# A change to a kernel

A Trainium2 kernel in raw Bass. Each change is traced through the code before it is run; then its result is given, and at the end why.

## The inputs

From the reference program:

~~~python
D_MODEL = 1024
BATCH = 1
SEQ = 512
DEPTH = 2
CHUNK = 64
Q_BLOCK = 128
DSA_Q_BLOCK = 64
ROPE_THETA = 10000.0
HEAD_DIM = 64
LN_EPS = 1e-5
DIFF_HEADS = 4
DIFF_V_DIM = 2 * HEAD_DIM
DSA_HEADS = 8
IDX_HEADS = 4
DSA_TOPK_MAX = 256
IDX_W_SCALE = (IDX_HEADS * HEAD_DIM) ** -0.5
FOX_HEADS = 8
N_BRANCH = 3
BRANCH_WIDTH = 512
N_EXPERTS = 32
N_GROUPS = 4
EXPERTS_PER_GROUP = N_EXPERTS // N_GROUPS
TOP_K = 2
D_EXPERT = 512
MOE_BLOCK = 128
DEEPNORM_ALPHA = (2 * DEPTH) ** 0.25
DEEPNORM_BETA = (8 * DEPTH) ** -0.25
DIFF_QK_WIDTH = DIFF_HEADS * 2 * HEAD_DIM
DIFF_V_WIDTH = DIFF_HEADS * DIFF_V_DIM
DSA_WIDTH = DSA_HEADS * HEAD_DIM
IDX_Q_WIDTH = IDX_HEADS * HEAD_DIM
FOX_WIDTH = FOX_HEADS * HEAD_DIM
IN_SPLITS = (DIFF_QK_WIDTH, DIFF_QK_WIDTH, DIFF_V_WIDTH,
             DSA_WIDTH, DSA_WIDTH, DSA_WIDTH,
             IDX_Q_WIDTH, HEAD_DIM, IDX_HEADS,
             FOX_WIDTH, FOX_WIDTH, FOX_WIDTH, FOX_HEADS,
             N_BRANCH * D_MODEL)
def setup_inputs(seed: int = 0) -> dict:
    key = jax.random.key(seed)
    ks = jax.random.split(key, 20)
    def nrm(k, shape, scale):
        return jax.random.normal(k, shape, jnp.float32) * scale
    x = nrm(ks[0], (BATCH, SEQ, D_MODEL), 1.0)
    offset = jax.random.randint(ks[1], (BATCH, 1), 0, SEQ, dtype=jnp.int32)
    positions = offset + jnp.arange(SEQ, dtype=jnp.int32)[None, :]
    return {
        'x': x,
        'positions': positions,
        'ln_in_g': 1.0 + nrm(ks[2], (D_MODEL,), 0.02),
        'ln_in_b': nrm(ks[3], (D_MODEL,), 0.02),
        'w_in': nrm(ks[4], (DEPTH, D_MODEL, IN_WIDTH), D_MODEL ** -0.5),
        'b_forget': 3.0 + nrm(ks[5], (DEPTH, FOX_HEADS), 0.5),
        'diff_lam': nrm(ks[6], (DEPTH, 4, HEAD_DIM), 0.1),
        'diff_norm_g': 1.0 + nrm(ks[7], (DEPTH, DIFF_V_DIM), 0.02),
        'w_br': nrm(ks[8], (DEPTH, N_BRANCH, BRANCH_WIDTH, D_MODEL),
                    BRANCH_WIDTH ** -0.5 * DEEPNORM_BETA),
        'w_o': nrm(ks[9], (DEPTH, D_MODEL, D_MODEL), D_MODEL ** -0.5 * DEEPNORM_BETA),
        'ln1_g': 1.0 + nrm(ks[10], (DEPTH, D_MODEL), 0.02),
        'ln1_b': nrm(ks[11], (DEPTH, D_MODEL), 0.02),
        'w_router': nrm(ks[12], (D_MODEL, N_EXPERTS), D_MODEL ** -0.5),
        'b_router': nrm(ks[13], (N_EXPERTS,), 0.01),
        'w_gate': nrm(ks[14], (DEPTH, N_EXPERTS, D_MODEL, D_EXPERT), D_MODEL ** -0.5),
        'w_up': nrm(ks[15], (DEPTH, N_EXPERTS, D_MODEL, D_EXPERT), D_MODEL ** -0.5),
        'w_down': nrm(ks[16], (DEPTH, N_EXPERTS, D_EXPERT, D_MODEL),
                      D_EXPERT ** -0.5 * DEEPNORM_BETA),
        'ln2_g': 1.0 + nrm(ks[17], (DEPTH, D_MODEL), 0.02),
        'ln2_b': nrm(ks[18], (DEPTH, D_MODEL), 0.02),
    }
def setup_inputs(seed=0):
    import zlib
    import numpy as np
    out = dict(_drawn_inputs(seed))
    spreads = {}
    factors = {'diff_norm_g': 3.552}
    for name, (base, spread) in spreads.items():
        noise = np.random.default_rng([zlib.crc32(name.encode()), seed]).standard_normal(out[name].shape)
        drawn = base * np.exp(spread * noise) if base else spread * noise
        out[name] = __import__('jax').numpy.asarray(drawn.astype(out[name].dtype))
    for name, factor in factors.items():
        out[name] = (out[name] * factor).astype(out[name].dtype)
    return out
~~~

## The kernel

This version passes the check below. Parts that the changes do not touch are left out, as marked.

~~~python
import math
from contextlib import ExitStack
import numpy as np
import concourse.bass as bass
from concourse import mybir
ALU = mybir.AluOpType
ACT = mybir.ActivationFunctionType
AX = mybir.AxisListType
F32 = mybir.dt.float32
BF16 = mybir.dt.bfloat16
I32 = mybir.dt.int32
F32R = mybir.dt.float32r
U32 = mybir.dt.uint32
P = 128
T = 512
NT = T // P
D = 1024
KD = D // P
DEPTH = 2
# ... lines 20 to 40 left out
PAIRS = 4
NSTEP = PAIRS * NT
Q_ORDER = (0, 3, 1, 2)
CAP = 64
NOV = (2 * T - 1) // CAP
OVQ = (T - 1) // CAP
NBLK = NEXP + NOV
# ... lines 48 to 53 stand in the diff
UNIT = PIECE // 4
# ... lines 55 to 59 left out
    def __init__(self, book, name, sem, turns=NTURN):
        self.book, self.sem, self.turns = book, sem, turns
# ... lines 62 to 64 left out
        book.live[name] = self.n
    def tick(self, key=None, by=1):
        s = self.book.scope
        self.n[s] += by
        if key is not None:
            self.marks[key] = (s, self.n[s])
        return by
# ... lines 72 to 85 left out
    def at(self, key, l=0, i=NTURN - 1):
        s, n = self.marks.get(key, ("pre", 0))
        return self.value(s, n, l, i)
# ... lines 89 to 94 left out
        self.totals, self.marks, self.live, self.where, self.scope = {}, {}, {}, {}, "pre"
# ... lines 96 to 99 left out
class Bank:
    def __init__(self, book, b, tensor, full, read):
        self.t = tensor
        self.full = Signal(book, f"bank{b}", full)
        self.read = read
def trunk(nc, book, ins, out):
# ... lines 106 to 111 left out
    with ExitStack() as ctx:
        def sb(name, shape, dt=F32):
            return ctx.enter_context(nc.sbuf_tensor(name, shape, dt))
        def signal(name, turns=NTURN):
            return Signal(book, name, ctx.enter_context(nc.semaphore(name)), turns)
# ... lines 117 to 122 stand in the diff
        hT_hi, hT_lo = sb("hT_hi", [P, KD, T], F32R), sb("hT_lo", [P, KD, T], F32R)
        w_hi, w_lo = sb("w_hi", [P, 2, UNIT], F32R), sb("w_lo", [P, 2, UNIT], F32R)
        ring = sb("ring", [P, RING, PIECE])
# ... lines 126 to 137 left out
        br = sb("br", [P, NEXP])
# ... lines 139 to 147 left out
        scr = sb("scr", [P, 18176])
        qT = scr[:, 0:2048].rearrange("p (b t) -> p b t", t=T)
        kT = scr[:, 2048:4096].rearrange("p (b t) -> p b t", t=T)
        v = scr[:, 4096:6144].rearrange("p (b t) -> p b t", t=T)
        yT = scr[:, 6144:10240].rearrange("p (b t) -> p b t", t=T)
        iqT = scr[:, 6144:7168].rearrange("p (b t) -> p b t", t=T)
        ikT = scr[:, 7168:7680]
        oT = scr[:, 10240:12288].rearrange("p (b t) -> p b t", t=T)
# ... lines 156 to 162 stand in the diff
        relu = [scr[:, 14336:14848], scr[:, 14848:15360]]
        ffx, ffe = scr[0:8, 15360:15872], scr[0:8, 15872:16384]
        lamv = scr[:, 7680:7936].rearrange("p (a d) -> p a d", d=HD)
        score3 = sb("score3", [P, T])
# ... lines 167 to 196 left out
        both = scr[:, RT + 816:RT + 880].bitcast(BF16).rearrange("p (t e) -> p t e", e=NEXP)
# ... lines 198 to 222 left out
        idle = ctx.enter_context(nc.semaphore("idle"))
# ... lines 224 to 229 left out
        land = [signal(f"land{s}", NTURN - 1) for s in range(XRING)]
# ... lines 231 to 252 left out
        p_ready = signal("p_ready")
# ... lines 254 to 259 stand in the diff
        scattered = signal("scattered")
# ... lines 261 to 280 left out
        pieces = ["idx"]
# ... lines 282 to 288 stand in the diff
            return slots[slot].rearrange("p (k c) -> p k c", k=k0)
        IDX_W, IWT, FFT = 424, 32, 64
        idx_cols = ring[:, in_slot["idx"], 0:KD * IDX_W].rearrange("p (k c) -> p k c", c=IDX_W)
        units = [(name, q) for name in pieces if name[1:] != "br" and name[:2] != "wo" for q in range(4)]
        unit_no = {unit: n for n, unit in enumerate(units)}
# ... lines 294 to 311 left out
        def wait_unit_used(eng, name, q, l):
# ... lines 313 to 315 left out
            else:
                b = book.where.get(key, 0)
                eng.wait_ge(bank[b].full.sem, bank[b].full.at(key, l))
        last_reader = {"wo0": ("m", NT - 1, 1), "wo1": ("m", NT - 1, 1)}
# ... lines 320 to 326 stand in the diff
            return Q_ORDER[n % NT]
        def tok(t):
            return slice(t * P, (t + 1) * P)
        with nc.Block() as block:
            def over_load(sp, one, j, b):
                sp.wait_ge(over_y.sem, over_y.value("over", 0, 0, b))
                alone(sp)
                e = sp.value_load(sched[0:1, bass.ds(j + 1, 1)], min_val=0, max_val=NEXP - 1)
                for s, w in enumerate((w_gate, w_up, w_down)):
                    src = w[one, bass.ds(e, 1)].rearrange("o q p c -> p (o q c)")
                    sp.dma_start(ring[:, s, :], src).then_inc(over_w.sem, over_w.tick(by=16))
                sp.wait_ge(over_y.sem, over_y.value("over", 1, 0, b))
                alone(sp)
            def alone(eng):
                eng.sem_inc(idle, 1)
# ... lines 342 to 345 left out
            def overflow(eng, l, body):
# ... lines 347 to 349 left out
                before = eng.snap(blocks_before[eng.engine], min_val=0, max_val=NOV * DEPTH)
# ... lines 351 to 358 left out
            def _(sp):
                book.scope = "pre"
                sp.dma_start(r1.bitcast(I32), positions[0].partition_broadcast(P)).then_inc(
                    pos_land.sem, pos_land.tick("all", 16))
                sp.dma_start(cf[:, :], c_f32).then_inc(pos_land.sem, pos_land.tick("all", 16))
                sp.dma_start(h[:, :, :], x[0].rearrange("(t p) d -> p t d", p=P)).then_inc(
                    x_land.sem, x_land.tick("all", 16))
                for src, dst in ((c_bf16, cb[:, :]),
# ... lines 367 to 370 left out
                    sp.dma_start(dst, src).then_inc(const_land.sem, const_land.tick("all", 16))
                count_blocks(sp)
                with sp.Fori(0, DEPTH) as l:
                    book.scope = "layer"
                    one = bass.ds(l, 1)
                    def multiplied(key, i=NTURN - 1):
                        b = book.where.get(key, 0)
                        sp.wait_ge(bank[b].full.sem, bank[b].full.at(key, l, i))
                        alone(sp)
                    def released(name):
                        if name in last_reader:
                            multiplied(last_reader[name])
                        else:
                            sp.wait_ge(lo_ready.sem, lo_ready.at((name, 3), l))
# ... lines 385 to 391 stand in the diff
                                    (b_forget[one, :].rearrange("o c -> c o"), b_f[FFT:FFT + 8, :]),
                                    (diff_lam[one].rearrange("o a d -> (o a d)").partition_broadcast(P),
                                     lamv[:, :, :].rearrange("p a d -> p (a d)")),
# ... lines 395 to 402 stand in the diff
                                     (w_in[one, :, COL["ik"]:COL["iw"] + 32].rearrange("o (k p) c -> p (o k) c", p=P),
# ... lines 404 to 406 left out
                        elif name[1:] == "br":
# ... lines 408 to 414 left out
                        for src, dst in parts:
                            sp.dma_start(dst, src).then_inc(land[s].sem, land[s].tick(name, 16))
                    def expert_piece(n, key, e):
                        s, m = expert_slot(n // 3, n % 3), n % 3
                        src = (w_gate, w_up, w_down)[m][one, e].rearrange("o q p c -> p (o q c)")
                        sp.dma_start(slots[s], src).then_inc(land[s].sem, land[s].tick(key, 16))
# ... lines 421 to 428 stand in the diff
                    with sp.Fori(0, NTURN - 1) as i:
                        book.scope = "pair"
                        for n in range(3 * EPT):
                            used(n, i)
                            after = n + XRING
# ... lines 434 to 442 left out
                    sp.wait_ge(got_used.sem, got_used.at(0, l))
                    alone(sp)
            @block.tensor
            def _(pe):
                mm = nc.tensor.matmul
                turn = {"pj": 0, "rope": 0}
                rope_src = {}
                def free(b, l=0, i=0):
                    pe.wait_ge(bank[b].read, bank[b].full.now(l, i))
                def filled(ins, b, key):
                    book.where[key] = b
                    ins.then_inc(bank[b].full.sem, bank[b].full.tick(key))
                def in_sbuf(b, key, l=0, i=NTURN - 1):
                    pe.wait_ge(bank[b].read, bank[b].full.at(key, l, i))
# ... lines 457 to 469 left out
                def split_product(out, a, b, first, last):
                    mm(out, a[0], b[1], start=first, stop=False)
                    mm(out, a[1], b[0], start=False, stop=False)
                    return mm(out, a[0], b[0], start=False, stop=last)
                def unit(name, q, l):
                    pe.wait_ge(lo_ready.sem, lo_ready.at((name, q), l))
                    parts = [unit_part(part, name, q) for part in (w_hi, w_lo)]
                    return lambda k, c=slice(None): [part[:, k, c] for part in parts]
                def hT(k, c=slice(None)):
                    return hT_hi[:, k, c], hT_lo[:, k, c]
                def project(key, l, name, q, b=None):
                    if b is None:
                        b = turn["pj"] % 4
                        turn["pj"] += 1
                    w = unit(name, q, l)
                    free(b, l)
                    for k in range(KD):
                        ins = split_product(bank[b].t, w(k), hT(k), k == 0, k == KD - 1)
                    filled(ins, b, key)
# ... lines 489 to 503 left out
                def landed(name, l):
                    s = in_slot[name]
                    pe.wait_ge(land[s].sem, land[s].at(name, l))
# ... lines 507 to 533 left out
                def queries_keys_values(br, l):
# ... lines 535 to 542 left out
                    first = turn["pj"]
                    turn["pj"] += NT
                    for q in range(4):
                        w = unit(name, q, l)
                        for t in range(NT):
# ... lines 548 to 550 left out
                            for k in range(2):
                                ins = split_product(bank[b].t, hT(2 * q + k, tok(t)), w(k), q + k == 0, q + k == 4)
# ... lines 553 to 555 left out
                            ins.then_inc(unit_used.sem, unit_used.tick((name, q)))
                def attention(br, l):
# ... lines 558 to 565 stand in the diff
                        pe.wait_ge(keep_ready.sem, keep_ready.at("keep", l))
                    for t in range(NT):
                        in_sbuf(book.where[(br + "v", t)], (br + "v", t), l)
                    def scores(n):
                        p, t = n // NT, tile_of(n)
                        W = width(t)
                        part = br != "s" or t == 0
# ... lines 573 to 578 left out
                        for j in range(2):
# ... lines 580 to 586 left out
                            else:
                                ins = mm(o[:, t * P:W], identb, causal_mask if br == "f" else chunk_mask,
                                         start=False, stop=True, skip_group_check=True)
                            filled(ins, b, ("score", br, n, j))
                    def turn_probs(n):
                        t = tile_of(n)
                        pe.wait_ge(p_ready.sem, p_ready.at((br, n), l))
                        for j in range(1 if br == "d" else 2):
                            b = 4 + (n % 2 if br == "d" else j)
                            free(b, l)
                            for k in range(t + 1):
# ... lines 598 to 606 stand in the diff
                            for k in range(t + 1):
                                ins = mm(bank[b].t[:, 0:P], ptb[:, n % 2, k * P:(k + 1) * P], v[:, k, tok(p)],
                                         start=(k == 0), stop=(k == t))
                        else:
                            for j in range(2):
                                in_sbuf(4 + j, ("pt", br, n, j), l)
                                for k in range(t + 1):
                                    ins = mm(bank[b].t[j * HD:(j + 1) * HD, 0:P],
                                             v[:, k, (2 * p + j) * HD:(2 * p + j + 1) * HD],
                                             ptb[:, n % 2, j * 512 + k * P:j * 512 + (k + 1) * P],
# ... lines 617 to 628 stand in the diff
                            values(n - 3)
                        if br == "d" and n >= 4:
# ... lines 631 to 648 stand in the diff
                    landed("wo1", l)
                    for t in range(NT):
                        for half in range(2):
                            b = 4 + (2 * t + half) % 4
                            free(b, l)
# ... lines 654 to 717 left out
                def expert_turn(l, i):
                    def piece_landed(e, m):
                        s, n = expert_slot(e, m), 3 * e + m
                        pe.wait_ge(land[s].sem, land[s].at(("first", n % XRING), l) + i * land[s].total["pair"]
# ... lines 722 to 751 left out
                book.scope = "pre"
# ... lines 753 to 759 stand in the diff
                count_blocks(pe)
                with pe.Fori(0, DEPTH) as l:
                    book.scope = "layer"
                    for b in range(4):
                        pe.wait_ge(bank[b].read, bank[b].full.now(l))
# ... lines 765 to 777 left out
                    for b in range(8):
                        pe.wait_ge(bank[b].read, bank[b].full.now(l))
# ... lines 780 to 782 left out
            def _(act):
                rope_n = [0]
                split = [0]
                def filled(b, key, l=0, i=NTURN - 1):
                    act.wait_ge(bank[b].full.sem, bank[b].full.at(key, l, i))
                def in_sbuf(b, key, l=0, i=NTURN - 1):
                    act.wait_ge(bank[b].read, bank[b].full.at(key, l, i))
                def copy(dst, b, src, scale=1.0):
                    nc.scalar.activation(dst, src, ACT.Copy, scale=scale).then_inc(bank[b].read, 1)
# ... lines 792 to 799 left out
                def split_to(last, l):
                    while split[0] <= unit_no[last]:
                        name, q = units[split[0]]
                        s = in_slot[name]
                        act.wait_ge(land[s].sem, land[s].at(name, l))
                        if split[0] >= 2:
                            wait_unit_used(act, *units[split[0] - 2], l)
                        nc.scalar.activation(unit_part(w_hi, name, q), raw_unit(name, q), ACT.Copy).then_inc(
                            hi_ready.sem, hi_ready.tick((name, q)))
                        split[0] += 1
                def take_z(key, l, scale=1.0, after=None):
# ... lines 811 to 816 left out
                    copy(z[r % 2], b, bank[b].t, scale)
                def take_projections(br, l):
# ... lines 819 to 825 stand in the diff
                            split_to(units[unit_no[key] + 1], l)
                            sc = SCALE if what == "q" else 1.0
                            if br == "f":
                                b = book.where.get(key, 0)
# ... lines 830 to 833 left out
                    split_to((br + "v", 3), l)
                    for t in range(NT):
                        b = book.where.get((br + "v", t), 0)
                        filled(b, (br + "v", t), l)
# ... lines 838 to 843 stand in the diff
                            act.wait_ge(max_ready.sem, max_ready.at((br, n), l))
                            if n >= 2:
                                for j in range(1 if br == "d" else 2):
                                    filled(4 + (n % 2 if br == "d" else j), ("pt", br, n - 2, j), l)
                            for j in range(2):
                                b = 2 * (n % 2) + j
# ... lines 850 to 865 stand in the diff
                                                     accum_out=ssq[m % 2]).then_inc(ssq_ready.sem, ssq_ready.tick(m))
                            else:
# ... lines 868 to 886 stand in the diff
                nc.scalar.activation(cos, z[1], ACT.Sin).then_inc(act_seq.sem, act_seq.tick("trig"))
                take_hT("ln0")
                act.wait_ge(const_land.sem, const_land.at("all"))
                nc.scalar.activation(wr_hi[:, 0:KD * NEXP], wr, ACT.Copy).then_inc(wr_hi_ready.sem, wr_hi_ready.tick("wr"))
                count_blocks(act)
                with act.Fori(0, DEPTH) as l:
# ... lines 893 to 902 left out
                    for t in range(1, NT):
                        for hd in range(IDX_H):
# ... lines 905 to 907 left out
                            nc.scalar.activation(relu[m % 2][:, 0:width(t)], bank[hd].t[:, 0:width(t)],
                                                 ACT.Relu).then_inc(bank[hd].read, 1)
# ... lines 910 to 922 left out
                    nc.scalar.activation(affT, bank[4].t[0:NEXP, :], ACT.Sigmoid).then_inc(
# ... lines 924 to 954 left out
            def _(dve):
# ... lines 956 to 960 left out
                def filled(b, key, l=0, i=NTURN - 1):
                    dve.wait_ge(bank[b].full.sem, bank[b].full.at(key, l, i))
                def in_sbuf(b, key, l=0, i=NTURN - 1):
                    dve.wait_ge(bank[b].read, bank[b].full.at(key, l, i))
                def split_to(last, l):
                    while split[0] <= unit_no[last]:
                        name, q = units[split[0]]
                        dve.wait_ge(hi_ready.sem, hi_ready.at((name, q), l))
                        V.tensor_tensor(unit_part(w_lo, name, q), raw_unit(name, q),
                                        unit_part(w_hi, name, q).bitcast(F32), ALU.subtract).then_inc(
                            lo_ready.sem, lo_ready.tick((name, q)))
                        split[0] += 1
                def take_hT(key, t, l):
                    for half in range(2):
                        b = 2 * (t % 2) + half
                        dst = slice(4 * half, 4 * half + 4), tok(t)
                        dve.wait_ge(hT_hi_ready.sem, hT_hi_ready.at((key, t, half), l))
                        V.tensor_tensor(hT_lo[:, dst[0], dst[1]], bank[b].t.rearrange("p (k c) -> p k c", c=P),
                                        hT_hi[:, dst[0], dst[1]].bitcast(F32), ALU.subtract).then_inc(bank[b].read, 1)
                def layer_norm(key, l, source):
# ... lines 981 to 989 left out
                    def normalise(t):
# ... lines 991 to 995 left out
                        V.scalar_tensor_tensor(h[:, t, :], h[:, t, :], rstd[:, t:t + 1], ln_b,
                                               ALU.mult, ALU.add).then_inc(h_ready.sem, h_ready.tick((key, t)))
# ... lines 998 to 1005 left out
                def rope(r, key, src_key, dst, l):
                    zb = book.where.get(src_key, 0)
                    in_sbuf(zb, src_key, l)
                    V.tensor_tensor(r1, z[r % 2], cos, ALU.mult).then_inc(dve_seq.sem, dve_seq.tick())
                    b = 4 + r % 2
                    filled(b, ("rope", r), l)
                    V.tensor_tensor(r2, bank[b].t, sin, ALU.mult).then_inc(bank[b].read, 1)
                    dve.wait_ge(dve_seq.sem, dve_seq.now(l))
                    in_sbuf(b, ("rope", r), l)
                    V.tensor_tensor(dst, r1, r2, ALU.add).then_inc(roped.sem, roped.tick(("n", r)))
# ... lines 1016 to 1032 left out
                def forget_sums(l):
                    in_sbuf(book.where.get("iwff", 0), "iwff", l)
                    V.scalar_tensor_tensor(ffe, ffx, -1.0, ffx, ALU.mult, ALU.min).then_inc(
# ... lines 1036 to 1041 left out
                    for part in range(3):
# ... lines 1043 to 1046 left out
                        V.tensor_copy(c_parts[32 * part:32 * part + 8, :], c_part).then_inc(
                            cum_ready.sem, cum_ready.tick("cum"))
                        dve.wait_ge(cum_ready.sem, cum_ready.now(l))
                def pick_keys(l, n, last):
                    for m in range(n, last):
                        t, r = 1 + m // (TOPK // 8), m % (TOPK // 8)
                        alone(dve)
                        link(V.max(top8, score[t]), l)
                        alone(dve)
                        link(V.match_replace(score[t], top8, score[t], TAKEN), l)
                        if r == TOPK // 8 - 1:
                            V.tensor_scalar(keep[:, (t - 1) * T:(t - 1) * T + width(t)], score[t], 0.5 * TAKEN, NEG,
                                            ALU.is_gt, ALU.mult).then_inc(keep_ready.sem, keep_ready.tick("keep"))
                def lambdas(l):
                    dve.wait_ge(lam_exp.sem, lam_exp.at("lam", l))
                    link(V.tensor_tensor(lamw[:, 6:7], lamw[:, 5:6], lamw[:, 4:5], ALU.subtract), l)
                    V.tensor_tensor(neg_lam, lamw[:, 6:7], laminit[:, 0:1], ALU.subtract).then_inc(
# ... lines 1064 to 1069 stand in the diff
                        filled(b, ("score", br, n, 0), l)
                        filled(b + 1, ("score", br, n, 1), l)
                        V.tensor_reduce(neg_max[n % 2], ps[:, b:b + 2, 0:W], AX.X, ALU.max, negate=True).then_inc(
                            max_ready.sem, max_ready.tick((br, n)))
                    def normalise(n):
# ... lines 1075 to 1081 left out
                        if br == "d":
                            link(V.tensor_tensor(rcl[n % 2], r[:, 1:2], neg_lam, ALU.mult), l)
                            link(V.tensor_scalar(pb[1], pb[1], rcl[n % 2], None, ALU.mult), l)
                            V.scalar_tensor_tensor(pb[0], pb[0], r[:, 0:1], pb[1], ALU.mult, ALU.add).then_inc(
                                p_ready.sem, p_ready.tick((br, n)))
                        else:
                            for j in range(2):
                                V.tensor_scalar(pb[j], pb[j], r[:, j:j + 1], None, ALU.mult).then_inc(
                                    p_ready.sem, p_ready.tick((br, n)))
                    def take_probs(n):
# ... lines 1092 to 1101 stand in the diff
                                               ALU.mult).then_inc(bank[b].read, 1)
                    for n in range(NSTEP + 3):
                        if n < NSTEP:
                            row_max(n)
                        if 1 <= n < NSTEP + 1:
                            normalise(n - 1)
                        if br != "d" and 2 <= n < NSTEP + 2:
# ... lines 1109 to 1133 stand in the diff
                            b = 4 + (2 * t + half) % 4
                            filled(b, ("m", t, half), l)
                            hh = h[:, t, half * 512:(half + 1) * 512]
                            V.scalar_tensor_tensor(hh, hh, ALPHA, bank[b].t, ALU.mult, ALU.add).then_inc(
                                bank[b].read, 1)
                            in_sbuf(b, ("m", t, half), l)
                    return source
                def route(l):
# ... lines 1142 to 1146 left out
                    V.tensor_copy(aff, bank[6].t[:, 0:P].rearrange("p (t e) -> p t e", e=NEXP)).then_inc(bank[6].read, 1)
# ... lines 1148 to 1202 left out
                    V.tensor_copy(cum, bank[5].t[:, P:P + NEXP]).then_inc(bank[5].read, 1)
# ... lines 1204 to 1236 left out
                def combine(l):
                    def source(t):
# ... lines 1239 to 1242 left out
                        V.scalar_tensor_tensor(h[:, t, :], got[t][1], wts_keep[:, 1, t:t + 1], h[:, t, :],
                                               ALU.mult, ALU.add).then_inc(got_used.sem, got_used.tick(t))
# ... lines 1245 to 1264 left out
                V.tensor_tensor(wr_lo[:, 0:KD * NEXP], wr, wr_hi[:, 0:KD * NEXP].bitcast(F32), ALU.subtract).then_inc(
                    wr_ready.sem, wr_ready.tick("wr"))
                for part in (wr_hi, wr_lo):
                    V.memset(part[:, KD * NEXP:WRW].bitcast(F32), 0.0).then_inc(wr_ready.sem, wr_ready.tick("wr"))
# ... lines 1269 to 1272 left out
                with dve.Fori(0, DEPTH) as l:
# ... lines 1274 to 1281 left out
                    V.tensor_scalar(iwT, bank[b_iw].t[IWT:IWT + IDX_H, :], (IDX_H * HD) ** -0.5, None,
                                    ALU.mult).then_inc(iwT_ready.sem, iwT_ready.tick("iwT"))
# ... lines 1284 to 1293 left out
                    link(V.tensor_tensor(pairs[:, :, 0, :], pairs[:, :, 0, :], pairs[:, :, 1, :], ALU.mult), l)
                    V.tensor_reduce(lamw[:, 2:4], pairs[:, :, 0, :], AX.X, ALU.add).then_inc(
                        lam_prod.sem, lam_prod.tick("lam"))
# ... lines 1297 to 1303 stand in the diff
                        if br_ != "f":
                            for what, dst in (("q", qT), ("k", kT)):
                                for n in range(KB):
                                    split_to(units[unit_no[br_ + what, n] + 2], l)
                                    rope(r, (br_ + what, n), (br_ + what, n), dst[:, n, :], l)
# ... lines 1309 to 1314 left out
                    def rows(e, i=0):
                        n = e % 2
                        filled(n, ("x", e), l, i)
                        V.tensor_copy(xT[n], bank[n].t.rearrange("p (k c) -> p k c", c=C)).then_inc(bank[n].read, 1)
                    rows(0)
                    with dve.Fori(0, NTURN) as i:
                        book.scope = "pair"
                        def hidden(e):
# ... lines 1323 to 1325 left out
                            V.tensor_tensor(hid[n], act_g[n], bank[b].t[C:2 * C, :], ALU.mult).then_inc(bank[b].read, 1)
# ... lines 1327 to 1339 left out
                    def over_block(j, b):
# ... lines 1341 to 1344 left out
                        V.tensor_tensor(hid[0], act_g[0], bank[2].t[C:2 * C, :], ALU.mult).then_inc(
# ... lines 1346 to 1354 left out
            def _(pool):
# ... lines 1356 to 1381 left out
                alone(pool)
# ... lines 1383 to 1389 stand in the diff
                for dst in (x_rows, y_rows[NEXP * C:, :]):
                    n, rest = divmod(dst.shape[0], P)
                    pool.dma_start(dst[0:n * P, :].rearrange("(n p) d -> p n d", p=P),
                                   zero_row.unsqueeze(1).to_broadcast([P, n, D])).then_inc(
                        zero_land.sem, zero_land.tick("all", 16))
                    if rest:
                        pool.dma_start(dst[n * P:, :], zero_row[0:rest, :]).then_inc(
                            zero_land.sem, zero_land.tick("all", 16))
                count_blocks(pool)
                with pool.Fori(0, DEPTH) as l:
                    book.scope = "layer"
                    for n in range(NSTEP):
                        pool.wait_ge(ssq_ready.sem, ssq_ready.at(n, l))
                        alone(pool)
                        G.tensor_scalar(rms_t[n % 2], ssq[n % 2], 1.0 / P, EPS, ALU.mult, ALU.add).then_inc(
                            pool_seq.sem, pool_seq.tick())
                        pool.wait_ge(pool_seq.sem, pool_seq.now(l))
                        alone(pool)
# ... lines 1408 to 1414 stand in the diff
                    inverse_roots("ln1", l)
# ... lines 1416 to 1431 left out
                    with pool.Fori(0, NTURN) as i:
# ... lines 1433 to 1438 left out
                        def store(e):
                            n = e % 2
                            pool.wait_ge(bank[6 + n].read, bank[6 + n].full.at(("y", e), l, i))
# ... lines 1442 to 1495 left out
    for part in range(3):
# ... lines 1497 to 1515 left out
    book = Book()
# ... lines 1517 to 1526 left out
~~~

## The check

Each version is built for the chip and then run in the instruction-level simulator with its race detector on. The run must end, and the outputs must be finite and agree with the reference within bounds. A version can fail by a data race, a semaphore race, a deadlock, NaN or inf, wrong values, a read of memory that it has not written, or a refusal by the build. The simulator fills memory that was never written with NaN and refuses most reads of bytes that still belong to an earlier tile.

## Change 1, to the kernel above

~~~diff
--- before.py
+++ after.py
@@ -48,6 +48,7 @@
 EPT = 4
 NTURN = NEXP // EPT
 RING = 4
+MRING = 3
 XRING = RING + 2
 PIECE = 4096
 CROWS = 72
@@ -117,6 +118,10 @@
         ps = ctx.enter_context(nc.psum_tensor("ps", [P, 8, 512], F32))
         bank = [Bank(book, b, ps[:, b, :], ctx.enter_context(nc.semaphore(f"bank{b}_full")),
                      ctx.enter_context(nc.semaphore(f"bank{b}_read"))) for b in range(8)]
+        OB = 8
+        bank += [Bank(book, OB + n, ps[:, 7, n * 256:(n + 1) * 256],
+                      ctx.enter_context(nc.semaphore(f"bank{OB + n}_full")),
+                      ctx.enter_context(nc.semaphore(f"bank{OB + n}_read"))) for n in range(2)]
         h = sb("h", [P, NT, D])
         with nc.sbuf_tensor("xslot", [P, XRING - RING, PIECE], F32) as xslot:
             pass
@@ -156,7 +161,7 @@
         pbuf = scr[:, 12288:14336].rearrange("p (n j k) -> p n j k", n=2, j=2)
         z = [scr[:, 12288:12800], scr[:, 12800:13312]]
         r1, r2 = scr[:, 13312:13824], scr[:, 13824:14336]
-        gate = [scr[:, 12288:12800], scr[:, 12800:13312]]
+        gate = ring[:, MRING, :].rearrange("p (c t) -> p c t", t=T)
         prod = scr[:, 13312:13824]
         ptb = scr[:, 14336:16384].rearrange("p (n w) -> p n w", n=2)
         wr = scr[:, 14336:14336 + KD * NEXP]
@@ -254,6 +259,7 @@
         ssq_ready = signal("ssq_ready")
         rms_ready = signal("rms_ready")
         y_ready = signal("y_ready")
+        gate_ready = signal("gate_ready")
         aff_ready = signal("aff_ready")
         hot_ready = signal("hot_ready")
         slot_ready = signal("slot_ready")
@@ -282,7 +288,7 @@
         for b in BRANCHES:
             pieces += [b + "q", b + "k", b + "v", b + "g0", b + "g1", b + "br"]
         pieces += ["wo0", "wo1"]
-        in_slot = {name: n % RING for n, name in enumerate(pieces)}
+        in_slot = {name: n % MRING for n, name in enumerate(pieces)}
         slots = [ring[:, s, :] for s in range(RING)]
         slots += [xslot[:, s, :] for s in range(XRING - RING)]
         def cols(slot, k0=KD):
@@ -320,7 +326,7 @@
         for b in BRANCHES:
             last_reader[b + "br"] = ("br", b, KD - 1)
         def expert_slot(e, m):
-            return (1, 2, 3, 0, 4, 5)[(3 * e + m) % XRING]
+            return (0, MRING, 1, 2, 4, 5)[(3 * e + m) % XRING]
         def width(t):
             return (t + 1) * P
         def tile_of(n):
@@ -385,7 +391,7 @@
                             alone(sp)
                     for n, name in enumerate(pieces):
                         s = in_slot[name]
-                        if n == RING:
+                        if n == MRING:
                             sp.wait_ge(h_ready.sem, h_ready.start(l))
                             alone(sp)
                             for src, dst in (
@@ -395,8 +401,8 @@
                                     (c_lam[one, :].rearrange("o c -> (o c)").partition_broadcast(P), laminit[:, :]),
                                     (diff_norm_g[one, :].rearrange("o c -> (o c)").partition_broadcast(P), norm_g[:, :])):
                                 sp.dma_start(dst, src).then_inc(small_land.sem, small_land.tick("all", 16))
-                        if n >= RING:
-                            released(pieces[n - RING])
+                        if n >= MRING:
+                            released(pieces[n - MRING])
                         if name == "idx":
                             parts = [(w_in[one, :, COL["iq"]:COL["iw"]].rearrange("o (k p) c -> p (o k) c", p=P),
                                       idx_cols[:, :, 0:320]),
@@ -421,8 +427,11 @@
                     def used(n, i=NTURN - 1):
                         multiplied(("y", n // 3) if n % 3 == 2 else ("gu", n // 3), i)
                     for n in range(XRING):
-                        if n < RING:
+                        if expert_slot(n // 3, n % 3) < MRING:
                             released([p_ for p_ in pieces if in_slot[p_] == expert_slot(n // 3, n % 3)][-1])
+                        elif n < RING:
+                            sp.wait_ge(y_ready.sem, y_ready.at("y", l))
+                            alone(sp)
                         else:
                             multiplied("router")
                         expert_piece(n, ("first", n), slice(n // 3, n // 3 + 1))
@@ -558,8 +567,7 @@
                     if br == "f":
                         pe.wait_ge(cum_ready.sem, cum_ready.at("cum", l))
                         for t in range(NT):
-                            for what in "qk":
-                                in_sbuf(book.where[(br + what, t)], (br + what, t), l)
+                            in_sbuf(book.where[(br + "k", t)], (br + "k", t), l)
                     else:
                         pe.wait_ge(roped.sem, roped.at((br + "k", KB - 1), l))
                     if br == "s":
@@ -598,9 +606,18 @@
                                 ins = nc.tensor.transpose(bank[b].t[:, k * P:(k + 1) * P],
                                                           pbuf[:, n % 2, j, k * P:(k + 1) * P], ident)
                             filled(ins, b, ("pt", br, n, j))
+                    def gate_half(n):
+                        c, part = divmod(n, 2)
+                        w = unit(br + "g" + str(c // 4), c % 4, l)
+                        if part == 0:
+                            free(6, l)
+                        for k in range(part * KD // 2, (part + 1) * KD // 2):
+                            ins = split_product(bank[6].t, w(k), hT(k), k == 0, k == KD - 1)
+                        if part:
+                            filled(ins, 6, ("g", br, c))
                     def values(n):
                         p, t = n // NT, tile_of(n)
-                        b = 6 + n % 2
+                        b = OB + n % 2
                         free(b, l)
                         if br == "d":
                             in_sbuf(4 + n % 2, ("pt", br, n, 0), l)
@@ -617,12 +634,13 @@
                                              start=(k == 0), stop=(k == t))
                         filled(ins, b, ("o", br, n))
                     def turn_normed(n):
-                        b = 6 + n % 2
+                        b = OB + n % 2
                         free(b, l)
                         filled(nc.tensor.transpose(bank[b].t[:, 0:P], onorm[n % 2], ident), b, ("on", n))
                     for n in range(NSTEP + 4):
                         if n < NSTEP:
                             scores(n)
+                            gate_half(n)
                         if 2 <= n < NSTEP + 2:
                             turn_probs(n - 2)
                         if 3 <= n < NSTEP + 3:
@@ -631,18 +649,16 @@
                             turn_normed(n - 4)
                 def gated_output(br, l):
                     for n in (NSTEP - 2, NSTEP - 1):
-                        b = 6 + n % 2
+                        b = OB + n % 2
                         in_sbuf(b, ("on", n) if br == "d" else ("o", br, n), l)
                     landed(br + "br", l)
                     wb = cols(in_slot[br + "br"], KB)
                     for c in range(KD):
-                        b = c % 2
-                        project(("g", br, c), l, br + "g" + str(c // 4), c % 4, b)
-                        free(2 + b, l)
+                        free(c % 4, l)
                         for k in range(KB):
-                            ins = mm(bank[2 + b].t, wb[:, k, c * P:(c + 1) * P], oT[:, k, :], start=(k == 0),
+                            ins = mm(bank[c % 4].t, wb[:, k, c * P:(c + 1) * P], oT[:, k, :], start=(k == 0),
                                      stop=(k == KB - 1))
-                        filled(ins, 2 + b, ("br", br, c))
+                        filled(ins, c % 4, ("br", br, c))
                 def output(l):
                     pe.wait_ge(y_ready.sem, y_ready.at("y", l))
                     landed("wo0", l)
@@ -753,7 +769,7 @@
                 pe.wait_ge(const_land.sem, const_land.at("all"))
                 transpose_h("ln0")
                 pe.wait_ge(wr_ready.sem, wr_ready.at("wr"))
-                for b in range(4, 8):
+                for b in range(4, OB + 2):
                     pe.sem_inc(bank[b].full.sem, bank[b].full.tick())
                     pe.sem_inc(bank[b].read, 1)
                 pe.sem_inc(over_y.sem, over_y.tick())
@@ -819,7 +835,7 @@
                     if br != "f":
                         for c in (KD - 2, KD - 1):
                             before = BRANCHES[BRANCHES.index(br) - 1]
-                            in_sbuf(2 + c % 2, ("br", before, c), l)
+                            in_sbuf(c % 4, ("br", before, c), l)
                     for what in "qk":
                         for n in range(KB):
                             key = (br + what, n)
@@ -838,6 +854,7 @@
                         copy(v[:, t, :], b, bank[b].t)
                     split_to((br + "g0", 1), l)
                 def attention(br, l):
+                    first = unit_no[br + "g0", 0]
                     for n in range(NSTEP + 4):
                         if n < NSTEP:
                             W = width(tile_of(n))
@@ -850,16 +867,19 @@
                                 nc.scalar.activation(pbuf[:, n % 2, j, 0:W], bank[b].t[:, 0:W], ACT.Exp,
                                                      bias=neg_max[n % 2][:, j:j + 1],
                                                      accum_out=psum_row[n % 2][:, j:j + 1]).then_inc(bank[b].read, 1)
+                            if n % 2:
+                                filled(6, ("g", br, n // 2), l)
+                                copy(gate[:, n // 2, :], 6, bank[6].t)
                         if 2 <= n < NSTEP + 2:
                             m = n - 2
                             b = 4 + (m % 2 if br == "d" else 0)
                             filled(b, ("pt", br, m, 0), l)
                             if m >= 2:
-                                filled(6 + m % 2, ("o", br, m - 2), l)
+                                filled(OB + m % 2, ("o", br, m - 2), l)
                             copy(ptb[:, m % 2, 0:width(tile_of(m))], b, bank[b].t[:, 0:width(tile_of(m))])
                         if 3 <= n < NSTEP + 3:
                             m = n - 3
-                            b = 6 + m % 2
+                            b = OB + m % 2
                             filled(b, ("o", br, m), l)
                             if br == "d":
                                 nc.scalar.activation(bank[b].t[:, P:2 * P], bank[b].t[:, 0:P], ACT.Square,
@@ -868,19 +888,20 @@
                                 copy(oT[:, m // NT, tok(tile_of(m))], b, bank[b].t[:, 0:P])
                         if br == "d" and n >= 4:
                             m = n - 4
-                            b = 6 + m % 2
+                            b = OB + m % 2
                             filled(b, ("on", m), l)
                             copy(oT[:, m // NT, tok(tile_of(m))], b, bank[b].t[:, 0:P])
+                        if n < NSTEP and n % 2:
+                            split_to(units[first + min(n // 2 + 2, KD - 1)], l)
                 def gates(br, l):
                     first = unit_no[br + "g0", 0]
+                    in_sbuf(6, ("g", br, KD - 1), l)
+                    alone(act)
                     for c in range(KD):
-                        b = c % 2
-                        split_to(units[min(first + c + 1, len(units) - 1)], l)
-                        filled(b, ("g", br, c), l)
-                        if c >= 2:
-                            in_sbuf(2 + b, ("br", br, c - 2), l)
-                        nc.scalar.activation(gate[b], bank[b].t, ACT.Sigmoid).then_inc(bank[b].read, 1)
-                    split_to(units[min(first + KD + 1, len(units) - 1)], l)
+                        nc.scalar.activation(gate[:, c, :], gate[:, c, :], ACT.Sigmoid).then_inc(
+                            gate_ready.sem, gate_ready.tick((br, c)))
+                        if c in (1, 3):
+                            split_to(units[min(first + KD + c // 2, len(units) - 1)], l)
                 book.scope = "pre"
                 act.wait_ge(angle_ready.sem, angle_ready.at("angles"))
                 nc.scalar.activation(sin, z[0], ACT.Sin).then_inc(act_seq.sem, act_seq.tick())
@@ -1064,6 +1085,7 @@
                         dve_seq.sem, dve_seq.tick())
                     link(V.tensor_scalar(norm_g[:, :], norm_g[:, :], laminit[:, 1:2], None, ALU.mult), l)
                 def attention(br, l):
+                    first = unit_no[br + "g0", 0]
                     def row_max(n):
                         W = width(tile_of(n))
                         b = 2 * (n % 2)
@@ -1092,10 +1114,10 @@
                         W = width(tile_of(n))
                         filled(5, ("pt", br, n, 1), l)
                         if n >= 2:
-                            filled(6 + n % 2, ("o", br, n - 2), l)
+                            filled(OB + n % 2, ("o", br, n - 2), l)
                         V.tensor_copy(ptb[:, n % 2, 512:512 + W], bank[5].t[:, 0:W]).then_inc(bank[5].read, 1)
                     def head_norm(n):
-                        b = 6 + n % 2
+                        b = OB + n % 2
                         dve.wait_ge(rms_ready.sem, rms_ready.at(n, l))
                         filled(b, ("o", br, n), l)
                         V.scalar_tensor_tensor(onorm[n % 2], bank[b].t[:, 0:P], rms[n % 2], norm_g[:, :], ALU.mult,
@@ -1109,25 +1131,27 @@
                             take_probs(n - 2)
                         if br == "d" and n >= 3:
                             head_norm(n - 3)
+                        if 2 <= n < NSTEP and n % 2 == 0:
+                            split_to(units[first + min(n // 2 + 1, KD - 1)], l)
                 def gated_sum(br, l):
                     if br == BRANCHES[0]:
                         dve.wait_ge(zero_land.sem, zero_land.at("all"))
                     first = unit_no[br + "g0", 0]
                     for c in range(KD):
-                        b = c % 2
-                        split_to(units[min(first + c + 1, len(units) - 1)], l)
+                        b = c % 4
                         if br == "f":
-                            pick_keys(l, 24 + 3 * c, 27 + 3 * c)
-                        in_sbuf(b, ("g", br, c), l)
-                        filled(2 + b, ("br", br, c), l)
+                            pick_keys(l, 32 + 2 * c, 34 + 2 * c)
+                        dve.wait_ge(gate_ready.sem, gate_ready.at((br, c), l))
+                        filled(b, ("br", br, c), l)
                         dst = yT[:, c, :] if br == BRANCHES[0] else prod
-                        V.tensor_tensor(dst, gate[b], bank[2 + b].t, ALU.mult).then_inc(bank[2 + b].read, 1)
-                        in_sbuf(2 + b, ("br", br, c), l)
+                        V.tensor_tensor(dst, gate[:, c, :], bank[b].t, ALU.mult).then_inc(bank[b].read, 1)
+                        in_sbuf(b, ("br", br, c), l)
                         if br != BRANCHES[0]:
                             V.tensor_tensor(yT[:, c, :], yT[:, c, :], prod, ALU.add).then_inc(
                                 y_ready.sem, y_ready.tick("y"))
                             dve.wait_ge(y_ready.sem, y_ready.now(l))
-                    split_to(units[min(first + KD + 1, len(units) - 1)], l)
+                        if c in (2, 4):
+                            split_to(units[min(first + KD + c // 2 - 1, len(units) - 1)], l)
                 def mixer_rows(l):
                     def source(t):
                         for half in range(2):
@@ -1297,7 +1321,7 @@
                     forget_sums(l)
                     lambdas(l)
                     for m in range(12):
-                        pick_keys(l, 2 * m, 2 * m + 2)
+                        pick_keys(l, 8 * m // 3, 8 * (m + 1) // 3)
                         split_to(units[unit_no["fq", 2] + m], l)
                     r = 3
                     for br_ in BRANCHES:
@@ -1383,7 +1407,7 @@
                 pool.wait_ge(const_land.sem, const_land.at("all"))
                 alone(pool)
                 inverse_roots("ln0")
-                pool.wait_ge(land[RING - 1].sem, land[RING - 1].at(pieces[RING - 1]))
+                pool.wait_ge(land[MRING - 1].sem, land[MRING - 1].at(pieces[MRING - 1]))
                 alone(pool)
                 G.memset(zero_row, 0.0).then_inc(pool_seq.sem, pool_seq.tick())
                 pool.wait_ge(pool_seq.sem, pool_seq.now())
@@ -1408,7 +1432,7 @@
                         G.tensor_tensor(rms[n % 2], rms_t[n % 2], m_half, ALU.pow).then_inc(
                             rms_ready.sem, rms_ready.tick(n))
                     for n in (NSTEP - 2, NSTEP - 1):
-                        b = 6 + n % 2
+                        b = OB + n % 2
                         pool.wait_ge(bank[b].full.sem, bank[b].full.at(("o", "s", n), l))
                         alone(pool)
                     norm_params("ln1", ln1_g, ln1_b, l)
~~~

### Trace

1. The hunks in order.
- `MRING = 3` is added beside `RING = 4`.
- Banks 8 and 9 (`OB = 8`) are two 256-column halves of `ps[:, 7, ...]`, each with its own full and read semaphores.
- `gate` moves from scr 12288:13312 to ring slot 3, as [8, 512].
- `gate_ready` is added.
- Mixer pieces rotate over slots 0 to 2. Expert slots become (0,3,1,2,4,5).
- Small loads move to piece 3. The first expert load of slot 3 waits on `y_ready`.
- PE attention for "f" drops the q wait. `gate_half` computes gates in bank 6 inside the attention loop.
- `values`, `turn_normed` and their readers move to `OB + n % 2`. The branch product uses banks 0 to 3.
- Pre-increments extend to banks 8 and 9.
- ACT copies bank 6 into `gate`, and the sigmoid is later applied in place. Splits move on ACT and DVE, and `pick_keys` ranges change.
- Pool waits on land[2] and on the OB banks.

2. Piece rotation. `pieces` holds 1 + 3*6 + 2 = 21 names. Slots run idx 0, q 1, k 2, v 0, g0 1, g1 2, br 0, repeating. The last "br" is piece 18 in slot 0, wo0 is in 1 and wo1 in 2. Piece 3 waits `released(pieces[0])`, and g0 waits for q's fourth `lo_ready`. Next q waits for g0's, and next v waits for PE's last "br" product. Each wait points to earlier work, so no cycle shows.

3. Does an expert load overwrite live gates? n=0 takes slot 0 after the last "br", n=2 slot 1 after wo0, and n=3 slot 2 after wo1. n=1 takes slot 3 after `y_ready.at("y", l)`. The last y tick follows `in_sbuf(b, ("br", br, c), l)`, so the final gate read has completed. In the next layer ACT first writes slot 3 after `filled(6, ("g", br, 0), l)`, a PE matmul later in order than the expert products that read slot 3. Both directions close.

4. Gate unit progress. PE at n=0,1 uses unit c=0, at n=2,3 c=1, and at n=14,15 c=7. For "f", DVE's twelfth pre-step reaches `unit_no["fq", 2] + 11` = 13, which is g0 part 1. For c=2, ACT splits at the end of n=1 after `filled(6, ...)` of c=0, DVE at the end of n=2, and PE needs it at n=4. For c=7, ACT splits at n=11 (5+2), DVE at n=12 (6+1), and PE needs it at n=14. The DVE lines that reach g0 part 1 for the other branches are left out.

5. Bank 6. Part 0 does `free(6, l)` and k=0..3, and part 1 does k=4..7 with stop. The scores between them write banks 2 and 3, `turn_probs` banks 4 and 5, and `values` and `turn_normed` the halves of bank 7, so no start clears bank 6. ACT copies 512 columns to `gate[:, n // 2, :]` on odd n. 8*512 = 4096 fits the slot. Before the sigmoids, `in_sbuf(6, ("g", br, KD - 1), l)` orders the copies, closing the same-engine read-after-write.

6. Gate reuse by the next branch: ACT waits for "br" 6 and 7 read on banks 2 and 3. DVE emits these after reading the gates in order, so `gate`, `oT` and `v` are free. `gate_ready` has key (br, c) before each DVE multiply. This place closes.

7. The dropped q wait. ACT copies all four q outputs before k. A k wait at t=3 stands behind every q copy on the same engine, and the bank read counts increase. It closes. `pick_keys` covers 0..31 before and 32+2*7..48 at the end. The old final bound was 27+21 = 48 also.

8. Can the halves hold their data? Half 0 is columns 0:256 and half 1 is 256:512. `values` uses 0:128, Square writes 128:256, and the transpose uses 0:128. The extents fit. PE's groups in these halves do not interleave, so one group's clearing of the bank's written bits does not break another's accumulation.

9. Are accesses to the two halves ordered between engines? The old outputs alternated over physical banks 6 and 7. Now both are bank 7, on the same 128 partitions. Take branch "f" or "s" and outputs 4 and 5. At PE loop n=7, `values(4)` fills bank 8. At ACT loop n=7, ACT waits on this and runs `copy(oT[:, m // NT, tok(tile_of(m))], b, bank[b].t[:, 0:P])` with m=4, reading half 0. At PE loop n=8, `values(5)` writes half 1. Its `free(b, l)` is on bank 9 and asks only for output 3's read, not output 4's.

10. Could another PE wait cover it? `scores(8)` frees banks 0 and 1, whose reads are exp(6) at ACT loop 6. `gate_half(8)` frees bank 6, copied at ACT n=7 before the m=4 output copy. `turn_probs(6)` waits for `p_ready` of 6, coming from exp(6) and DVE. Its free of bank 4 and `in_sbuf(4, ("pt", br, 5, 0))` are met by the ptb copy of m=5 at ACT n=7, again before the output copy. Bank 5 is DVE's copy. No wait covers ACT's read of output 4. After that ptb copy increments, PE may start writing half 1 while ACT reads half 0.

11. First trip and last trip: `values(1)` at PE n=4 has only the initial free of bank 9, while output 0 is copied at ACT n=3, after ptb copy 1. `values(15)` at PE n=18 likewise does not wait for output 14. For "d" there is more: `nc.scalar.activation(bank[b].t[:, P:2 * P], bank[b].t[:, 0:P], ACT.Square,` and DVE's `head_norm` touch one half while PE fills the other. The Trainium skill's PSUM page says that two engines touching one bank in one 32-partition quadrant together collide even at disjoint columns, and that guards must go by bank and quadrant. Separate semaphores for the halves do not give this.

12. Leaving the attention loop: `gated_output` waits for both OB reads before PE later writes the full bank 7, so that boundary is ordered. The extra increments for banks 8 and 9 match read and full by one each. These do not help the steady loop.

13. Weighing. Ring reuse, gate progress for "f" and read-after-write close on printed lines. The open place is bank 7, shared by PE writes and ACT or DVE accesses to the other half, from output 1 of the first attention on. Column addresses are disjoint, so a detector going by bytes alone would not report it; one going by bank would. The forecast is a PSUM bank conflict, reported as a data race, met before any later numeric effect.

Verdict before the run: it fails with a data race (chance of passing: 32 in 100).

### Result

The version failed with a data race.

~~~text
PsumBankConflict: PSUM bank conflict (core 0): PE WRITE(ps) and the earlier Activation READ(ps) both use PSUM bank 7, partitions 0-31, and nothing orders them: the earlier instruction is Activation instruction #73 and engine PE is only synchronized with Activation instructions through #72.
Prior Instruction I-5180 : ACT Activation wait:S[bank8_full]>=R[Activation_tmp_5177] out=[dt.float32@scr_set+10240:[[18176, 128], [1, 128]]] in=[dt.float32@ps_set+3584:[[4096, 128], [1, 128]], 0, 1, 0] func=ActivationFunctionType.Copy  update:S[bank8_read]++1
Current Instruction I-1331 :  PE Matmult wait:S[bank4_read]>=R[PE_tmp_1319] out=[dt.float32@ps_set+3840:[[4096, 64], [1, 128]]] in=[dt.float32@scr_set+15360:[[18176, 128], [1, 128]], dt.float32@scr_set+4096:[[18176, 128], [1, 64]]] start_tensor_calc=True stop_tensor_calc=False tile_size=(128, 64) tile_position=(0, 0) 
~~~

## Trying a fix

Steps 9 to 11 found this fault. Activation I-5180, waiting on bank8_full, reads offset 3584, half 0; PE I-1331 writes 3840, half 1. PE is synchronized through #72, the copy is #73. All PE, ACT and DVE uses of bank 7 need one order, including branch "d".

~~~diff
--- before.py
+++ after.py
@@ -620,4 +620,5 @@
                         b = OB + n % 2
                         free(b, l)
+                        free(OB + (n + 1) % 2, l)
                         if br == "d":
                             in_sbuf(4 + n % 2, ("pt", br, n, 0), l)
@@ -883,4 +884,6 @@
                             filled(b, ("o", br, m), l)
                             if br == "d":
+                                if m >= 1:
+                                    filled(OB + (m + 1) % 2, ("on", m - 1), l)
                                 nc.scalar.activation(bank[b].t[:, P:2 * P], bank[b].t[:, 0:P], ACT.Square,
                                                      accum_out=ssq[m % 2]).then_inc(ssq_ready.sem, ssq_ready.tick(m))
@@ -1119,4 +1122,6 @@
                     def head_norm(n):
                         b = OB + n % 2
+                        if n >= 1:
+                            in_sbuf(OB + (n + 1) % 2, ("on", n - 1), l)
                         dve.wait_ge(rms_ready.sem, rms_ready.at(n, l))
                         filled(b, ("o", br, n), l)
~~~

The second `free` holds `values(n)` until output n-1 is read. In "d", Square(m) follows `turn_normed(m - 1)`, and `head_norm(m)` follows the copy of "on" m-1, so the halves never overlap in time. The new risk is a cycle of waits; each wait points to the same or an earlier loop trip, at work issued without the waiter, so none shows. Left-out users of bank 7 and faults hidden behind this first stop weigh more. Chance of passing: 77 in 100.

The patched version passed the check.

The run confirms that the three added waits order bank 7 for the detector and bring no deadlock; the patched version was not run on a chip. They cure the fault: `values(n)` gives up its overlap with the reads of output n-1, and "d" also holds Square and `head_norm` back. The gates stay inside the attention loop. The message showed only the "f" pair, so the two "d" waits, never tested alone, are not proven necessary by a run.

## Why change 1 failed

The rule that decides the case is that accesses by different engines must be ordered per bank and 32-partition quadrant, not per column. Both the message and the Trainium skill's PSUM page give it. Before the change, neighbouring outputs lay in physical banks 6 and 7, each with one full and read semaphore pair, so `free(b, l)` covered the whole bank.

The page measured a TensorE write against a ScalarE read, disjoint columns included, as a hardware error, mostly with wrong data read. A chip would be harmed if the two overlap in time; no chip run is shown.

The trace in hindsight. The forecast of the failure was right. Step 9 decided it, step 10 excluded the other waits, and step 11 named the very pair reported, `values(1)` against the copy of output 0.

Step 4 is false in "`unit_no["fq", 2] + 11` = 13": "idx" takes units 0 to 3 and "fq" 4 to 7, so the sum is 6 + 11 = 17. That is still g0 part 1, so its conclusion stands.

The result settles step 13's doubt: for accesses of two engines in PSUM the detector goes by bank and quadrant, not by bytes. Step 4 left the DVE splits for the other branches open on unprinted lines; the patched version keeps them and met no deadlock. The "d" conflict in step 11 was not the one reported. In the patched version `free(OB + (n + 1) % 2, l)` and the waits on ("on", m - 1) and ("on", n - 1) order those accesses.

To carry over. When a change splits one PSUM bank into column ranges with separate semaphores, check that every engine's access to one range is ordered against the other engines' accesses to every other range in the same bank and quadrant.
